# A change to a kernel

A Trainium2 kernel in raw Bass. Each change is traced through the code before it is run; then its result is given, and at the end why.

## The inputs

From the reference program:

~~~python
D_MODEL = 1024
BATCH = 1
SEQ = 256
DEPTH = 2
N_MIXERS = 2
WINDOWS = (128, 512, 2048)
DILATIONS = (1, 4, 16)
N_GROUPS = len(WINDOWS)
N_HEADS = 16
HEAD_DIM = D_MODEL // N_HEADS
ROPE_THETA = 10000.0
POOL_SIZES = (2, 4, 8, 16)
N_POOL_GROUPS = len(POOL_SIZES)
POOL_CH = D_MODEL // N_POOL_GROUPS
D_FF = ((8 * D_MODEL // 3 + 255) // 256) * 256
N_EXPERTS = 8
TOP_K = 2
D_FF_EXPERT = 7 * D_MODEL // 2
MOE_BLOCK = 256
RMS_EPS = 1e-6
MASK_VALUE = -1e30
kernel_name = 'hybrid_dilated_attn_pool_moe_trunk'
_drawn_inputs = setup_inputs
def setup_inputs(seed: int = 0) -> dict:
    key = jax.random.key(seed)
    ks = jax.random.split(key, 16)
    n_even = (DEPTH + 1) // 2
    n_odd = DEPTH // 2
    f32 = jnp.float32
    def nrm(k, shape, fan_in):
        return jax.random.normal(k, shape, f32) * (fan_in ** -0.5)
    def gain(k, shape):
        return 1.0 + 0.1 * jax.random.normal(k, shape, f32)
    return {
        'x': jax.random.normal(ks[0], (BATCH, SEQ, D_MODEL), f32),
        'mix_norm': gain(ks[1], (DEPTH, D_MODEL)),
        'ffn_norm': gain(ks[2], (DEPTH, D_MODEL)),
        'attn_w_qkv': nrm(ks[3], (n_even, D_MODEL, N_GROUPS * 3 * D_MODEL), D_MODEL),
        'attn_w_o': nrm(ks[4], (n_even, D_MODEL, D_MODEL), D_MODEL),
        'pool_w': nrm(ks[5], (n_odd, N_POOL_GROUPS, POOL_CH, POOL_CH), POOL_CH),
        'pool_scale': gain(ks[6], (n_odd, D_MODEL)),
        'dense_w_gate': nrm(ks[7], (n_even, D_MODEL, D_FF), D_MODEL),
        'dense_w_up': nrm(ks[8], (n_even, D_MODEL, D_FF), D_MODEL),
        'dense_w_down': nrm(ks[9], (n_even, D_FF, D_MODEL), D_FF),
        'moe_router': nrm(ks[10], (n_odd, D_MODEL, N_EXPERTS), D_MODEL),
        'moe_w_gate': nrm(ks[11], (n_odd, N_EXPERTS, D_MODEL, D_FF_EXPERT), D_MODEL),
        'moe_w_up': nrm(ks[12], (n_odd, N_EXPERTS, D_MODEL, D_FF_EXPERT), D_MODEL),
        'moe_w_down': nrm(ks[13], (n_odd, N_EXPERTS, D_FF_EXPERT, D_MODEL), D_FF_EXPERT),
        'final_norm': gain(ks[14], (D_MODEL,)),
    }
def setup_inputs(seed=0):
    import zlib
    import numpy as np
    out = dict(_drawn_inputs(seed))
    spreads = {}
    factors = {}
    for name, (base, spread) in spreads.items():
        noise = np.random.default_rng([zlib.crc32(name.encode()), seed]).standard_normal(out[name].shape)
        drawn = base * np.exp(spread * noise) if base else spread * noise
        out[name] = __import__('jax').numpy.asarray(drawn.astype(out[name].dtype))
    for name, factor in factors.items():
        out[name] = (out[name] * factor).astype(out[name].dtype)
    return out
~~~

## The kernel

This version passes the check below. Parts that the changes do not touch are left out, as marked.

~~~python
from contextlib import ExitStack
import concourse.bass as bass
from concourse import mybir
ALU = mybir.AluOpType
ACT = mybir.ActivationFunctionType
AX = mybir.AxisListType
F32 = mybir.dt.float32
F32R = mybir.dt.float32r
I32 = mybir.dt.int32
P = 128
SEQ = 256
TT = SEQ // P
D = 1024
KD = D // P
GROUPS = 3
HEADS = 16
HD = 64
QW = 256
QUARTERS = D // QW
QH = QW // HD
D_FF = 2816
FB = 256
N_FB = D_FF // FB
E = 8
D_FFE = 3584
EB = 512
N_EB = D_FFE // EB
POOL_SIZES = (2, 4, 8, 16)
PG = len(POOL_SIZES)
EPS = 1e-6
MASKED = -1e30
SCALE = HD ** -0.5
UNIT = 2048
RAW = 4
RING = 11
SPLIT = 3
N_QKV = QUARTERS * GROUPS * 3
U_WO = N_QKV
U_DENSE = U_WO + QUARTERS
U_POOL = U_DENSE + 3 * N_FB
U_MOE = U_POOL + 1
UE = 6 * N_EB
N_STEP = HEADS * TT // 2
DENSE_SEQ = []
# ... lines 45 to 49 left out
MOE_SEQ = []
# ... lines 51 to 55 left out
EXPERT_SLOT = [_j % RING for _j in range(2 * RING)]
# ... lines 57 to 59 left out
def slot_before(j):
    n = j - 1
    while EXPERT_SLOT[n % UE] != EXPERT_SLOT[j]:
        n -= 1
    return n
# ... lines 65 to 70 left out
PIECES = tuple((n, t) for n in range(2) for t in range(TT))
ORDER = []
# ... lines 73 to 89 left out
          ("piece", 12), ("piece", 13), ("split", U_WO + 4), ("piece", 14), ("turn x", 0), ("piece", 15),
          ("turn x", 1), ("split", U_WO + 5), ("split", U_WO + 6)]
START = 1
CONSTS = 16 * 5
SCATTER = ((0, 0, 7), (0, 1, 6), (1, 0, 3), (1, 1, 5))
def program(nc, x_in, ffn_norm, w_qkv, w_o, pool_w, pool_scale, w_gate, w_up, w_down,
            router, e_gate, e_up, e_down, final_norm, mask_in, cos_in, sin_in, ident_in, iota_in,
            before_in, poolmat_in, inv_count_in,
            gain_col_in, out):
    ctx = ExitStack()
    with ctx:
        def sb(name, shape, dt=F32, scope=ctx):
            return scope.enter_context(nc.sbuf_tensor(name, shape, dt))
        def sem(name):
            return ctx.enter_context(nc.semaphore(name))
# ... lines 105 to 111 left out
        hn = sb("hn", [P, TT, D], F32, twin)
        twin.close()
        hn_hi = sb("hn_hi", [P, TT, D], F32R)
        rows = sb("rows", [P, 3, D])
        gain_col = sb("gain_col", [P, 4, KD])
        ident = sb("ident", [P, P])
        iota = sb("iota", [P, SEQ])
        before = sb("before", [P, TT, SEQ])
# ... lines 120 to 125 left out
        gate_w = sb("gate_w", [P, TT, E])
        rank3 = sb("rank3", [P, 2, TT, E, E])
        inv_count = sb("inv_count", [P, TT, PG])
# ... lines 129 to 162 left out
        xg_hi = sb("xg_hi", [P, KD, P], F32R)
        xg_lo = sb("xg_lo", [P, KD, P], F32R)
        sg = sb("sg", [P, EB])
        h = sb("h", [P, EB])
        hT_hi = sb("hT_hi", [P, 4, P], F32R)
        hT_lo = sb("hT_lo", [P, 4, P], F32R)
        pick = sb("pick", [P, TT, P], F32R)
        place = sb("place", [P, SEQ], F32R)
        def hidden_T(b):
            if b < N_EB - 1:
                return hT_hi, hT_lo
            return [half[:, EB:2 * EB].rearrange("p (k s) -> p k s", k=4) for half in (y_hi, y_lo)]
# ... lines 175 to 178 left out
        ps = [ctx.enter_context(nc.psum_tensor(f"bank{n}", [P, 512], F32)) for n in range(8)]
# ... lines 180 to 184 left out
        first_hi_ready, first_lo_ready, y_first_ready = sem("first_hi_ready"), sem("first_lo_ready"), sem("y_first_ready")
        hi_ready, lo_ready, unit_used = sem("hi_ready"), sem("lo_ready"), sem("unit_used")
        ss_ready, var_ready, std_ready = sem("ss_ready"), sem("var_ready"), sem("std_ready")
        ss1_ready, hT1_ready = sem("ss1_ready"), sem("hT1_ready")
        rstd_ready, hn_ready = sem("rstd_ready"), sem("hn_ready")
# ... lines 190 to 208 left out
        overs_summed, routed, tie_ready = sem("overs_summed"), sem("routed"), sem("tie_ready")
        pick_ready, gather_ready = sem("pick_ready"), sem("gather_ready")
        xg_hi_ready, xg_lo_ready = sem("xg_hi_ready"), sem("xg_lo_ready")
        silu_ready, h_ready, htr_ready = sem("silu_ready"), sem("h_ready"), sem("htr_ready")
        hT_hi_ready, hT_lo_ready = sem("hT_hi_ready"), sem("hT_lo_ready")
        place_tr, place_ready = sem("place_tr"), sem("place_ready")
        y_hi_ready, y_lo_ready = sem("y_hi_ready"), sem("y_lo_ready")
        scatter_ready, x_added, out_stored = sem("scatter_ready"), sem("x_added"), sem("out_stored")
        block = ctx.enter_context(nc.Block())
        def unit_source(u):
            if u < U_WO:
                c, g, part = u // 9, u % 9 // 3, u % 3
                n = (g * 3 + part) * D + c * QW
                return w_qkv[0, :, n:n + QW].rearrange("(k p) n -> p k n", p=P)
            if u < U_DENSE:
                n = (u - U_WO) * QW
                return w_o[0, n:n + QW, :].rearrange("(k p) n -> p k n", p=P)
            if u < U_POOL:
                kind, b = DENSE_SEQ[u - U_DENSE]
                if kind == "down":
                    return w_down[0, b * FB:(b + 1) * FB, :].rearrange("(k p) n -> p k n", p=P)
                w = w_gate if kind == "gate" else w_up
                return w[0, :, b * FB:(b + 1) * FB].rearrange("(k p) n -> p k n", p=P)
            return pool_w[0].rearrange("g (k p) n -> p (g k) n", p=P)
# ... lines 233 to 244 left out
        def home(u, i=0):
            if u < U_MOE:
                return raw[:, u % RAW, :], raw_landed[u % RAW], 16 * (u // RAW + 1)
            e, j = divmod(u - U_MOE, UE)
            before, uses = ring_uses(j)
            slot = EXPERT_SLOT[j]
            return ring[slot], ring_landed[slot], 16 * (before + 1 + uses * e) + 16 * uses * i
        def split_hi(act, u, i=0):
            where, landed, value = home(u, i)
            act.wait_ge(landed, value)
            if u >= SPLIT:
                act.wait_ge(unit_used, u + 1 - SPLIT + UE * i)
            nc.scalar.activation(w_hi[:, u % SPLIT, :], where, ACT.Copy).then_inc(hi_ready, 1)
        def split_lo(dve, u, i=0):
            dve.wait_ge(hi_ready, u + 1 + UE * i)
            nc.vector.tensor_tensor(w_lo[:, u % SPLIT, :], home(u, i)[0],
                                    w_hi[:, u % SPLIT, :].bitcast(F32), ALU.subtract).then_inc(lo_ready, 1)
# ... lines 262 to 268 left out
        def split_last_lo(dve, u, i, round_):
            where = home(u, i)[0]
            for half, ready in ((0, first_lo_ready), (1, lo_ready)):
                if half == 0:
                    dve.wait_ge(first_hi_ready, round_)
                else:
                    dve.wait_ge(hi_ready, u + 1 + UE * i)
                c = slice(half * UNIT // 2, (half + 1) * UNIT // 2)
                nc.vector.tensor_tensor(w_lo[:, u % SPLIT, c], where[:, c], w_hi[:, u % SPLIT, c].bitcast(F32),
                                        ALU.subtract).then_inc(ready, 1)
        def rstd(m, t):
            return stat[:, m, 6 + t:7 + t]
        def halves(u, at, n):
            return w_hi[:, u % SPLIT, at:at + n], w_lo[:, u % SPLIT, at:at + n]
        def product(bank, hi, lo, w, start, stop):
            nc.tensor.matmul(bank, hi, w[0], start=start, stop=False)
            nc.tensor.matmul(bank, hi, w[1], start=False, stop=False)
            return nc.tensor.matmul(bank, lo, w[0], start=False, stop=stop)
# ... lines 287 to 290 left out
        def _(sp):
            def load(src, home):
                where, landed, _value = home
                sp.dma_start(where.rearrange("p (k n) -> p k n", k=src.shape[1]), src).then_inc(landed, 16)
            sp.dma_start(ident[:, :], ident_in).then_inc(ident_landed, 16)
            sp.dma_start(x[:, :, :], x_in.rearrange("(t p) d -> p t d", p=P)).then_inc(x_landed, 16)
            for u in range(U_MOE):
                if u >= RAW:
                    sp.wait_ge(lo_ready, u - RAW + 1)
                load(unit_source(u), home(u))
            sp.wait_ge(o_ready, N_STEP)
            late = {7: (unit_used, U_POOL),
                    8: (tr_ready, 12),
                    9: (logits_ready, 1),
                    10: (hnsplit_lo, TT)}
            for j in range(UE):
                if j in late:
                    sp.wait_ge(*late[j])
                elif j >= RING:
                    sp.wait_ge(lo_ready, U_MOE + slot_before(j) + 1)
                elif j >= 3:
                    sp.wait_ge(lo_ready, U_MOE - RAW + j - 3 + 1)
                load(expert_source(j, 0), home(U_MOE + j))
            def expert(i, e):
                for j in range(UE):
                    sp.wait_ge(lo_ready, U_MOE + slot_before(j) + 1 + i * UE)
                    load(expert_source(j, e), home(U_MOE + j, i))
            with sp.Fori(1, E) as e:
                expert(e, e)
            sp.wait_ge(routed, 1)
            more = sp.value_load(over_i[0:1, 0:1], min_val=0, max_val=1)
            with sp.If(more != 0):
                with sp.Fori(0, E) as e:
                    expert(e + E, e)
            with sp.Else():
                sp.nop()
            for q in range(2 * TT):
                t, n = q // 2, q % 2
                cols = slice(n * 512, (n + 1) * 512)
                sp.wait_ge(hn_ready, TT + q + 1)
                sp.dma_start(out[t * P:(t + 1) * P, cols], hn[:, t, cols]).then_inc(out_stored, 16)
            sp.wait_ge(out_stored, 16 * 2 * TT)
        @block.gpsimd
        def _(pool):
            nc.gpsimd.memset(spare[:, 0:1], 1.0).then_inc(tie_ready, 1)
            nc.gpsimd.memset(ones[:, :], 1.0).then_inc(tie_ready, 1)
            for e in range(E):
                if e:
                    nc.gpsimd.memset(tie[:, e, 0:e], 1.0).then_inc(tie_ready, 1)
                nc.gpsimd.memset(tie[:, e, e:E], 0.0).then_inc(tie_ready, 1)
            for n in range(N_QKV * 2 // 3):
                pool.wait_ge(rope_read, n + 1)
                c, g, part = n // (2 * GROUPS), n // 2 % GROUPS, n % 2
                if c >= 2:
                    pool.wait_ge(scores_ready, 4 * (c - 1))
                nc.gpsimd.tensor_tensor(qkT[:, c % 2, part, g].rearrange("p a t -> p (a t)"), roped[:, n % 2],
                                        rot[:, n % 2], ALU.add).then_inc(rope_ready, 1)
            pool.wait_ge(o_ready, N_STEP)
            pool.dma_start(poolmat_in_f32[:, :, :, :].rearrange("p g t n -> p (g t) n"),
                           poolmat_in.rearrange("g (t p) n -> p (g t) n", p=P)).then_inc(late_landed, 16)
            pool.dma_start(inv_count[:, :, :], inv_count_in.rearrange("(t p) g -> p t g", p=P)).then_inc(late_landed, 16)
            pool.dma_start(router_sb[:, :, :], router[0].rearrange("(k p) e -> p k e", p=P)).then_inc(late_landed, 16)
            for t in range(TT):
                pool.wait_ge(hnsplit_hi, t + 1)
                nc.gpsimd.tensor_tensor(a_lo[:, t * D:(t + 1) * D], hn[:, t, :], a_hi[:, t * D:(t + 1) * D].bitcast(F32),
                                        ALU.subtract).then_inc(hnsplit_lo, 1)
        MEMSETS = 2 * E + 1
        @block.scalar
        def _(act):
            act.dma_start(gain_col[:, :, :], gain_col_in.rearrange("p (m k) -> p m k", m=4)).then_inc(gains_landed, 16)
            def load_table(func, n=0):
                nc.scalar.activation(spare[:, 1 + n:2 + n], spare[:, 0:1], func)
            def squares(m):
                nc.scalar.activation(hn[:, 0, :], x[:, 0, :], ACT.Square, accum_out=stat[:, m, 0:1]).then_inc(ss_ready, 1)
            def root(m):
                act.wait_ge(var_ready, m + 1)
                nc.scalar.activation(stat[:, m, 4:4 + TT], stat[:, m, 2:2 + TT], ACT.Sqrt).then_inc(std_ready, 1)
# ... lines 368 to 371 left out
            def split_all(m, turns):
                for k in range(KD):
                    if k % 2 == 0:
                        act.wait_ge(tr_ready, turns + k // 2 + 1)
                    split_turned(m, k)
# ... lines 377 to 387 left out
            squares(0)
            root(0)
            for dst, src in ((iota[:, :], iota_in),
                             (before[:, :, :], before_in.rearrange("(t p) d -> p t d", p=P)),
                             (rows[:, 0, :], pool_scale[0:1, :].to_broadcast([P, D])),
                             (rows[:, 1, :], ffn_norm[1:2, :].to_broadcast([P, D])),
                             (rows[:, 2, :], final_norm.rearrange("(a n) -> a n", a=1).to_broadcast([P, D]))):
# ... lines 395 to 482 left out
            for t in range(TT):
                act.wait_ge(hn_ready, t + 1)
                nc.scalar.activation(a_hi[:, t * D:(t + 1) * D], hn[:, t, :], ACT.Copy).then_inc(hnsplit_hi, 1)
            act.wait_ge(shifted_ready, 1)
            nc.scalar.activation(route[:, :, 2, :], route[:, :, 1, :], ACT.Exp).then_inc(weights_exp, 1)
            split_hi(act, U_MOE + 2)
            def gather(g):
                for n in range(2):
                    act.wait_ge(gather_ready, 4 * g + 2 * n + 1)
                    nc.scalar.activation(xg_hi[:, 4 * n:4 * n + 4, :],
                                         ps[(3, 5)[n]][:, :].rearrange("p (k s) -> p k s", k=4), ACT.Copy)\
                        .then_inc(xg_hi_ready, 1)
            def expert(i, last):
                at = U_MOE + i * UE
                load_table(ACT.Silu, 1)
                for j, (kind, b, half) in enumerate(MOE_SEQ):
                    if kind == "up" and half == 0:
                        act.wait_ge(unit_used, at + j)
                        act.wait_ge(h_ready, START + i * N_EB + b)
                        nc.scalar.activation(sg[:, :], ps[2 + b % 2][:, :], ACT.Silu).then_inc(silu_ready, 1)
                    if half == 1 and (kind == "gate" and b or kind == "down" and b == N_EB - 2):
                        d = b - 1 if kind == "gate" else b + 1
                        act.wait_ge(htr_ready, START + i * N_EB + d + 1)
                        nc.scalar.activation(hidden_T(d)[0][:, :, :], ps[6][:, :].rearrange("p (k s) -> p k s", k=4), ACT.Copy)\
                            .then_inc(hT_hi_ready, 1)
                    if (kind, b, half) == ("up", 1, 1):
                        act.wait_ge(place_tr, i + 1)
                        nc.scalar.activation(place[:, :], ps[7][:, 0:SEQ], ACT.Copy).then_inc(place_ready, 1)
                    if last and j + 2 == UE - 1:
                        split_last_hi(act, U_MOE + UE - 1, i)
                    elif j and (j + 2 < UE or not last):
                        split_hi(act, U_MOE + j + 2, i)
                for n in range(2):
                    if last and n == 0:
                        act.wait_ge(y_first_ready, (i + 1) // E)
                    else:
                        act.wait_ge(unit_used, at + UE)
                    nc.scalar.activation(y_hi[:, n * 512:(n + 1) * 512], ps[n][:, :], ACT.Copy)\
                        .then_inc(y_hi_ready, 1)
                if not last:
                    gather(i + 1)
                    split_hi(act, U_MOE + UE + 2, i)
            def round_of_experts(first):
                gather(first)
                with act.Fori(0, E - 1) as e:
                    expert(e + first, False)
                expert(first + E - 1, True)
                load_table(ACT.Sqrt, 2 if first else 0)
                act.wait_ge(x_added, START + 4 * (first + E))
            round_of_experts(0)
            act.wait_ge(routed, 1)
# ... lines 534 to 545 left out
        def _(dve):
            dve.wait_ge(tie_ready, MEMSETS)
            def squares(m):
                nc.vector.tensor_tensor_reduce(out=hn[:, 1, :], in0=x[:, 1, :], in1=x[:, 1, :], scale=1.0, scalar=0.0,
                                               op0=ALU.mult, op1=ALU.add, accum_out=stat[:, m, 1:2])\
                    .then_inc(ss1_ready, 1)
# ... lines 552 to 572 left out
            def split_all(m, before_these):
                split_turned(m, before_these, range(KD))
# ... lines 575 to 705 left out
                .then_inc(router_ready, 1)
            split_all(2, 2 * KD + QUARTERS)
            dve.wait_ge(consts_landed, CONSTS)
            for q, (n, t) in enumerate(PIECES):
                if n == 0:
                    dve.wait_ge(pooled, 1)
                else:
                    dve.wait_ge(unit_used, U_POOL + 1)
                for g in (2 * n, 2 * n + 1):
                    c = slice(g * 256, (g + 1) * 256)
# ... lines 716 to 761 left out
            def pick_slots(i, first):
                shift = 0 if first == 0 else P
                for t in range(TT):
                    nc.vector.tensor_scalar(pick[:, t, :], iota[:, shift:shift + P], posm[:, t, bass.ds(i - first, 1)],
                                            None, ALU.is_equal).then_inc(pick_ready, 1)
            def gather(g):
                for n in range(2):
                    dve.wait_ge(gather_ready, 4 * g + 2 * n + 2)
                    nc.vector.tensor_copy(xg_lo[:, 4 * n:4 * n + 4, :],
                                          ps[(2, 4)[n]][:, :].rearrange("p (k s) -> p k s", k=4)).then_inc(xg_lo_ready, 1)
            def expert(i, first, last):
                at = U_MOE + i * UE
                for j, (kind, b, half) in enumerate(MOE_SEQ):
                    if j and MOE_SEQ[j - 1][0] == "up" and MOE_SEQ[j - 1][2] == 1:
                        d = MOE_SEQ[j - 1][1] + i * N_EB
                        dve.wait_ge(unit_used, at + j)
                        dve.wait_ge(silu_ready, d + 1)
                        dve.wait_ge(htr_ready, START + d)
                        nc.vector.tensor_tensor(h[:, :], sg[:, :], ps[4 + MOE_SEQ[j - 1][1] % 2][:, :], ALU.mult)\
                            .then_inc(h_ready, 1)
                    if half == 1 and (kind == "gate" and b or kind == "down" and b == N_EB - 2):
                        d = b - 1 if kind == "gate" else b + 1
                        dve.wait_ge(hT_hi_ready, i * N_EB + d + 1)
                        h_hi, h_lo = hidden_T(d)
                        nc.vector.tensor_tensor(h_lo[:, :, :], ps[6][:, :].rearrange("p (k s) -> p k s", k=4),
                                                h_hi[:, :, :].bitcast(F32), ALU.subtract).then_inc(hT_lo_ready, 1)
                    if (kind, b, half) == ("gate", 3, 0) and not last:
                        dve.wait_ge(place_tr, i + 1)
                        pick_slots(i + 1, first)
                    if last and j + 2 == UE - 1:
                        split_last_lo(dve, U_MOE + UE - 1, i, (i + 1) // E)
                    elif j and (j + 2 < UE or not last):
                        split_lo(dve, U_MOE + j + 2, i)
                for n in range(2):
                    dve.wait_ge(y_hi_ready, 2 * i + n + 1)
                    cols = slice(n * 512, (n + 1) * 512)
                    nc.vector.tensor_tensor(y_lo[:, cols], ps[n][:, :], y_hi[:, cols].bitcast(F32), ALU.subtract)\
                        .then_inc(y_lo_ready, 1)
                if not last:
                    gather(i + 1)
                for q, (n, t, bank) in enumerate(SCATTER):
                    dve.wait_ge(scatter_ready, 4 * i + q + 1)
                    cols = x[:, t, n * 512:(n + 1) * 512]
                    nc.vector.scalar_tensor_tensor(cols, ps[bank][:, :], gate_w[:, t, bass.ds(i - first, 1)], cols,
                                                   ALU.mult, ALU.add).then_inc(x_added, 1)
                if not last:
                    split_lo(dve, U_MOE + UE + 2, i)
            def round_of_experts(first):
                if first:
                    pick_slots(first, first)
                else:
                    split_lo(dve, U_MOE + 1)
                gather(first)
                if not first:
                    split_lo(dve, U_MOE + 2)
                if not first:
                    dve.wait_ge(overs_summed, 1)
                    nc.vector.tensor_scalar(over_i[:, :], ps[7][:, 0:1], 1.0, None, ALU.min).then_inc(routed, 1)
                with dve.Fori(0, E - 1) as e:
                    expert(e + first, first, False)
                expert(first + E - 1, first, True)
                dve.wait_ge(x_added, START + 4 * (first + E))
            for counter in (h_ready, hT_lo_ready, x_added, y_lo_ready):
                dve.sem_inc(counter, START)
# ... lines 826 to 847 left out
        def _(pe):
# ... lines 849 to 1058 left out
            def gather(g):
                for n in range(2):
                    for src, bank in ((a_hi, ps[(3, 5)[n]]), (a_lo, ps[(2, 4)[n]])):
                        for q in range(4):
                            for t in range(TT):
                                c = t * D + (4 * n + q) * P
                                last = nc.tensor.matmul(bank[:, q * P:(q + 1) * P], src[:, c:c + P],
                                                        pick[:, t, :], start=t == 0, stop=t == TT - 1)
                        last.then_inc(gather_ready, 1)
            def turn_hidden(i, b):
                pe.wait_ge(h_ready, START + i * N_EB + b + 1)
                pe.wait_ge(hT_lo_ready, START + i * N_EB + b)
                if b == 0:
                    pe.wait_ge(x_added, START + 4 * i)
                for q in range(4):
                    last = nc.tensor.transpose(ps[6][:, q * P:(q + 1) * P], h[:, q * P:(q + 1) * P], ident[:, :])
                last.then_inc(htr_ready, 1)
            def expert(i, last_one):
                at = U_MOE + i * UE
                for j, (kind, b, half) in enumerate(MOE_SEQ):
                    u = U_MOE + j
                    if kind == "gate" and b == 0:
                        pe.wait_ge(xg_hi_ready, 2 * i + half + 1)
                        pe.wait_ge(xg_lo_ready, 2 * i + half + 1)
                    if kind == "gate" and half == 0:
                        if b == 1:
                            pe.wait_ge(x_added, START + 4 * i)
                        elif b:
                            pe.wait_ge(h_ready, START + i * N_EB + b - 1)
                    if kind == "down" and half == 0:
                        pe.wait_ge(hT_lo_ready, START + i * N_EB + b + 1)
                        if b == 0:
                            pe.wait_ge(y_lo_ready, START + 2 * i)
                    in_parts = last_one and j == UE - 1
                    if in_parts:
                        pe.wait_ge(first_lo_ready, (i + 1) // E)
                    else:
                        pe.wait_ge(lo_ready, at + j + 1)
                    if kind == "down":
                        h_hi, h_lo = hidden_T(b)
                        for k in range(2):
                            if in_parts and k:
                                pe.wait_ge(lo_ready, at + j + 1)
                            for n in range(2):
                                first = b == 0 and half == 0 and k == 0
                                final = b == N_EB - 1 and half == 1 and k == 1
                                last = product(ps[n][:, :], h_hi[:, 2 * half + k, :], h_lo[:, 2 * half + k, :],
                                               halves(u, k * D + n * 512, 512), first, final)
                                if in_parts and k and n == 0:
                                    last.then_inc(y_first_ready, 1)
                    else:
                        bank = ps[(2 if kind == "gate" else 4) + b % 2]
                        for k in range(4):
                            q = 4 * half + k
                            last = product(bank[:, :], xg_hi[:, q, :], xg_lo[:, q, :], halves(u, k * 512, 512),
                                           q == 0, q == KD - 1)
                    last.then_inc(unit_used, 1)
                    if kind == "gate" and half == 0 and b:
                        turn_hidden(i, b - 1)
                    if (kind, b, half) == ("up", 1, 0):
                        pe.wait_ge(x_added, START + 4 * i)
                        for t in range(TT):
                            last = nc.tensor.transpose(ps[7][:, t * P:(t + 1) * P], pick[:, t, :].bitcast(F32), ident[:, :])
                        last.then_inc(place_tr, 1)
                    if (kind, b, half) == ("down", N_EB - 2, 0):
                        turn_hidden(i, N_EB - 1)
                if not last_one:
                    pe.wait_ge(pick_ready, TT * (i + 2))
                    gather(i + 1)
                pe.wait_ge(place_ready, i + 1)
                for q, (n, t, bank) in enumerate(SCATTER):
                    if t == 0:
                        pe.wait_ge(y_lo_ready, START + 2 * i + n + 1)
                    if q == 2 and not last_one:
                        pe.wait_ge(xg_hi_ready, 2 * i + 4)
                    cols = slice(n * 512, (n + 1) * 512)
                    nc.tensor.matmul(ps[bank][:, :], place[:, t * P:(t + 1) * P], y_hi[:, cols], start=True, stop=False)
                    nc.tensor.matmul(ps[bank][:, :], place[:, t * P:(t + 1) * P], y_lo[:, cols], start=False, stop=True)\
                        .then_inc(scatter_ready, 1)
            def round_of_experts(first):
                pe.wait_ge(pick_ready, TT * (first + 1))
                if first:
                    pe.wait_ge(x_added, START + 4 * first)
                pe.wait_ge(hnsplit_hi, TT)
                pe.wait_ge(hnsplit_lo, TT)
                gather(first)
                if not first:
                    pe.wait_ge(over_ready, 1)
                    nc.tensor.matmul(ps[7][:, 0:1], ones[:, :], over[:, 0:1], start=True, stop=True)\
                        .then_inc(overs_summed, 1)
                with pe.Fori(0, E - 1) as e:
                    expert(e + first, False)
                expert(first + E - 1, True)
            pe.sem_inc(htr_ready, START)
            round_of_experts(0)
            pe.wait_ge(routed, 1)
# ... lines 1155 to 1160 left out
def shape_constants():
# ... lines 1162 to 1169 left out
        rows = slice(t * P, (t + 1) * P)
# ... lines 1171 to 1177 left out
    inv_count = np.zeros((SEQ, PG), np.float32)
# ... lines 1179 to 1183 left out
    ident = np.eye(P, dtype=np.float32)
    iota = np.tile(np.arange(SEQ, dtype=np.float32), (P, 1))
    before = np.triu(np.ones((SEQ, SEQ), np.float32), 1)
    return order, dict(mask_in=mask, cos_in=cos, sin_in=sin, ident_in=ident, iota_in=iota,
                       before_in=before, poolmat_in=pool, inv_count_in=inv_count)
INPUTS = ("x", "mix_norm", "ffn_norm", "attn_w_qkv", "attn_w_o", "pool_w", "pool_scale", "dense_w_gate",
          "dense_w_up", "dense_w_down", "moe_router", "moe_w_gate", "moe_w_up", "moe_w_down", "final_norm")
def kernel(**inputs):
# ... lines 1192 to 1203 left out
    args = [nc.dram_tensor(f"in_{name}", a.shape, mb.dt.from_np(a.dtype), kind="ExternalInput").ap()
            for name, a in arrays.items()]
    args.append(nc.dram_tensor("out_0", (SEQ, D), F32, kind="ExternalOutput").ap())
# ... lines 1207 to 1212 left out
~~~

## The check

Each version is built for the chip and then run in the instruction-level simulator with its race detector on. The run must end, and the outputs must be finite and agree with the reference within bounds. A version can fail by a data race, a semaphore race, a deadlock, NaN or inf, wrong values, a read of memory that it has not written, or a refusal by the build. The simulator fills memory that was never written with NaN and refuses most reads of bytes that still belong to an earlier tile.

## Change 1, to the kernel above

~~~diff
--- before.py
+++ after.py
@@ -7,6 +7,7 @@
 F32 = mybir.dt.float32
 F32R = mybir.dt.float32r
 I32 = mybir.dt.int32
+U32 = mybir.dt.uint32
 P = 128
 SEQ = 256
 TT = SEQ // P
@@ -90,11 +91,12 @@
           ("piece", 12), ("piece", 13), ("split", U_WO + 4), ("piece", 14), ("turn x", 0), ("piece", 15),
           ("turn x", 1), ("split", U_WO + 5), ("split", U_WO + 6)]
 START = 1
-CONSTS = 16 * 5
+CONSTS = 16 * 6
+EMPTY = SEQ
 SCATTER = ((0, 0, 7), (0, 1, 6), (1, 0, 3), (1, 1, 5))
 def program(nc, x_in, ffn_norm, w_qkv, w_o, pool_w, pool_scale, w_gate, w_up, w_down,
             router, e_gate, e_up, e_down, final_norm, mask_in, cos_in, sin_in, ident_in, iota_in,
-            before_in, poolmat_in, inv_count_in,
+            before_in, poolmat_in, inv_count_in, token_in,
             gain_col_in, out):
     ctx = ExitStack()
     with ctx:
@@ -168,6 +170,11 @@
         hT_lo = sb("hT_lo", [P, 4, P], F32R)
         pick = sb("pick", [P, TT, P], F32R)
         place = sb("place", [P, SEQ], F32R)
+        picked = rows[:, 0, :]
+        token_f32 = sb("token_f32", [P, TT, 2])
+        token = sb("token", [P, TT, 2], F32R)
+        row_of = sb("row_of", [P, 1], U32)
+        hn_rows = nc.dram_tensor("hn_rows", (SEQ + 1, D), F32, kind="Internal").ap()
         def hidden_T(b):
             if b < N_EB - 1:
                 return hT_hi, hT_lo
@@ -213,7 +220,10 @@
         hT_hi_ready, hT_lo_ready = sem("hT_hi_ready"), sem("hT_lo_ready")
         place_tr, place_ready = sem("place_tr"), sem("place_ready")
         y_hi_ready, y_lo_ready = sem("y_hi_ready"), sem("y_lo_ready")
+        token_ready, row_sum_ready, row_of_ready = sem("token_ready"), sem("row_sum_ready"), sem("row_of_ready")
+        empty_stored, rows_stored, picked_landed, picked_tr = sem("empty_stored"), sem("rows_stored"), sem("picked_landed"), sem("picked_tr")
         scatter_ready, x_added, out_stored = sem("scatter_ready"), sem("x_added"), sem("out_stored")
+        MEMSETS = 2 * E + 2
         block = ctx.enter_context(nc.Block())
         def unit_source(u):
             if u < U_WO:
@@ -276,6 +286,8 @@
                 c = slice(half * UNIT // 2, (half + 1) * UNIT // 2)
                 nc.vector.tensor_tensor(w_lo[:, u % SPLIT, c], where[:, c], w_hi[:, u % SPLIT, c].bitcast(F32),
                                         ALU.subtract).then_inc(ready, 1)
+        def gathers_before(g):
+            return 0 if isinstance(g, int) and g == 0 else g - E + 1
         def rstd(m, t):
             return stat[:, m, 6 + t:7 + t]
         def halves(u, at, n):
@@ -295,6 +307,10 @@
             sp.dma_start(ident[:, :], ident_in).then_inc(ident_landed, 16)
             sp.dma_start(x[:, :, :], x_in.rearrange("(t p) d -> p t d", p=P)).then_inc(x_landed, 16)
             for u in range(U_MOE):
+                if u == RAW:
+                    sp.wait_ge(tie_ready, MEMSETS)
+                    for n in range(2):
+                        sp.dma_start(hn_rows[EMPTY:EMPTY + 1, n * EB:(n + 1) * EB], sg[0:1, :]).then_inc(empty_stored, 16)
                 if u >= RAW:
                     sp.wait_ge(lo_ready, u - RAW + 1)
                 load(unit_source(u), home(u))
@@ -310,6 +326,10 @@
                     sp.wait_ge(lo_ready, U_MOE + slot_before(j) + 1)
                 elif j >= 3:
                     sp.wait_ge(lo_ready, U_MOE - RAW + j - 3 + 1)
+                if j == RING - 1:
+                    sp.wait_ge(hn_ready, TT)
+                    sp.dma_start(hn_rows[0:SEQ, :].rearrange("(t p) d -> p t d", p=P), hn[:, :, :]).then_inc(rows_stored, 16)
+                    sp.wait_ge(rows_stored, 16)
                 load(expert_source(j, 0), home(U_MOE + j))
             def expert(i, e):
                 for j in range(UE):
@@ -334,6 +354,7 @@
         def _(pool):
             nc.gpsimd.memset(spare[:, 0:1], 1.0).then_inc(tie_ready, 1)
             nc.gpsimd.memset(ones[:, :], 1.0).then_inc(tie_ready, 1)
+            nc.gpsimd.memset(sg[:, :], 0.0).then_inc(tie_ready, 1)
             for e in range(E):
                 if e:
                     nc.gpsimd.memset(tie[:, e, 0:e], 1.0).then_inc(tie_ready, 1)
@@ -354,7 +375,14 @@
                 pool.wait_ge(hnsplit_hi, t + 1)
                 nc.gpsimd.tensor_tensor(a_lo[:, t * D:(t + 1) * D], hn[:, t, :], a_hi[:, t * D:(t + 1) * D].bitcast(F32),
                                         ALU.subtract).then_inc(hnsplit_lo, 1)
-        MEMSETS = 2 * E + 1
+            pool.wait_ge(empty_stored, 32)
+            pool.wait_ge(rows_stored, 16)
+            for e in range(1, E):
+                pool.wait_ge(row_of_ready, e)
+                if e > 1:
+                    pool.wait_ge(picked_tr, 2 * (e - 1))
+                nc.gpsimd.indirect_dma_start(picked, None, hn_rows[:, :],
+                                             bass.IndirectOffsetOnAxis(ap=row_of[:, 0:1], axis=0)).then_inc(picked_landed, 16)
         @block.scalar
         def _(act):
             act.dma_start(gain_col[:, :, :], gain_col_in.rearrange("p (m k) -> p m k", m=4)).then_inc(gains_landed, 16)
@@ -388,6 +416,7 @@
             squares(0)
             root(0)
             for dst, src in ((iota[:, :], iota_in),
+                             (token_f32[:, :, :], token_in.rearrange("(t p) c -> p t c", p=P)),
                              (before[:, :, :], before_in.rearrange("(t p) d -> p t d", p=P)),
                              (rows[:, 0, :], pool_scale[0:1, :].to_broadcast([P, D])),
                              (rows[:, 1, :], ffn_norm[1:2, :].to_broadcast([P, D])),
@@ -486,13 +515,15 @@
             act.wait_ge(shifted_ready, 1)
             nc.scalar.activation(route[:, :, 2, :], route[:, :, 1, :], ACT.Exp).then_inc(weights_exp, 1)
             split_hi(act, U_MOE + 2)
+            def gathered_hi(n):
+                nc.scalar.activation(xg_hi[:, 4 * n:4 * n + 4, :],
+                                     ps[(3, 5)[n]][:, :].rearrange("p (k s) -> p k s", k=4), ACT.Copy)\
+                    .then_inc(xg_hi_ready, 1)
             def gather(g):
                 for n in range(2):
-                    act.wait_ge(gather_ready, 4 * g + 2 * n + 1)
-                    nc.scalar.activation(xg_hi[:, 4 * n:4 * n + 4, :],
-                                         ps[(3, 5)[n]][:, :].rearrange("p (k s) -> p k s", k=4), ACT.Copy)\
-                        .then_inc(xg_hi_ready, 1)
-            def expert(i, last):
+                    act.wait_ge(gather_ready, 4 * gathers_before(g) + 2 * n + 1)
+                    gathered_hi(n)
+            def expert(i, last, by_rows):
                 at = U_MOE + i * UE
                 load_table(ACT.Silu, 1)
                 for j, (kind, b, half) in enumerate(MOE_SEQ):
@@ -508,6 +539,10 @@
                     if (kind, b, half) == ("up", 1, 1):
                         act.wait_ge(place_tr, i + 1)
                         nc.scalar.activation(place[:, :], ps[7][:, 0:SEQ], ACT.Copy).then_inc(place_ready, 1)
+                    if by_rows and not last and j >= UE - 2:
+                        n = j - (UE - 2)
+                        act.wait_ge(picked_tr, 2 * i + n + 1)
+                        gathered_hi(n)
                     if last and j + 2 == UE - 1:
                         split_last_hi(act, U_MOE + UE - 1, i)
                     elif j and (j + 2 < UE or not last):
@@ -520,13 +555,15 @@
                     nc.scalar.activation(y_hi[:, n * 512:(n + 1) * 512], ps[n][:, :], ACT.Copy)\
                         .then_inc(y_hi_ready, 1)
                 if not last:
-                    gather(i + 1)
+                    if not by_rows:
+                        gather(i + 1)
                     split_hi(act, U_MOE + UE + 2, i)
+            act.wait_ge(empty_stored, 32)
             def round_of_experts(first):
                 gather(first)
                 with act.Fori(0, E - 1) as e:
-                    expert(e + first, False)
-                expert(first + E - 1, True)
+                    expert(e + first, False, first == 0)
+                expert(first + E - 1, True, first == 0)
                 load_table(ACT.Sqrt, 2 if first else 0)
                 act.wait_ge(x_added, START + 4 * (first + E))
             round_of_experts(0)
@@ -706,6 +743,7 @@
                 .then_inc(router_ready, 1)
             split_all(2, 2 * KD + QUARTERS)
             dve.wait_ge(consts_landed, CONSTS)
+            nc.vector.tensor_copy(token[:, :, :], token_f32[:, :, :]).then_inc(token_ready, 1)
             for q, (n, t) in enumerate(PIECES):
                 if n == 0:
                     dve.wait_ge(pooled, 1)
@@ -764,13 +802,25 @@
                 for t in range(TT):
                     nc.vector.tensor_scalar(pick[:, t, :], iota[:, shift:shift + P], posm[:, t, bass.ds(i - first, 1)],
                                             None, ALU.is_equal).then_inc(pick_ready, 1)
+            def picked_lo(i, n):
+                dve.wait_ge(xg_hi_ready, 2 * (i + 1) + n + 1)
+                nc.vector.tensor_tensor(xg_lo[:, 4 * n:4 * n + 4, :],
+                                        ps[(3, 5)[n]][:, :].rearrange("p (k s) -> p k s", k=4),
+                                        xg_hi[:, 4 * n:4 * n + 4, :].bitcast(F32), ALU.subtract).then_inc(xg_lo_ready, 1)
             def gather(g):
                 for n in range(2):
-                    dve.wait_ge(gather_ready, 4 * g + 2 * n + 2)
+                    dve.wait_ge(gather_ready, 4 * gathers_before(g) + 2 * n + 2)
                     nc.vector.tensor_copy(xg_lo[:, 4 * n:4 * n + 4, :],
                                           ps[(2, 4)[n]][:, :].rearrange("p (k s) -> p k s", k=4)).then_inc(xg_lo_ready, 1)
+            def add_scattered(i, first, q):
+                n, t, bank = SCATTER[q]
+                dve.wait_ge(scatter_ready, 4 * i + q + 1)
+                cols = x[:, t, n * 512:(n + 1) * 512]
+                nc.vector.scalar_tensor_tensor(cols, ps[bank][:, :], gate_w[:, t, bass.ds(i - first, 1)], cols,
+                                               ALU.mult, ALU.add).then_inc(x_added, 1)
             def expert(i, first, last):
                 at = U_MOE + i * UE
+                by_rows = first == 0 and not last
                 for j, (kind, b, half) in enumerate(MOE_SEQ):
                     if j and MOE_SEQ[j - 1][0] == "up" and MOE_SEQ[j - 1][2] == 1:
                         d = MOE_SEQ[j - 1][1] + i * N_EB
@@ -788,24 +838,29 @@
                     if (kind, b, half) == ("gate", 3, 0) and not last:
                         dve.wait_ge(place_tr, i + 1)
                         pick_slots(i + 1, first)
+                    if (kind, b, half) == ("up", 4, 0) and by_rows:
+                        dve.wait_ge(row_sum_ready, i + 1)
+                        nc.vector.tensor_scalar(row_of[:, :], ps[7][:, SEQ:SEQ + 1], float(EMPTY), None, ALU.add)\
+                            .then_inc(row_of_ready, 1)
+                    if by_rows and j >= UE - 2:
+                        picked_lo(i, j - (UE - 2))
                     if last and j + 2 == UE - 1:
                         split_last_lo(dve, U_MOE + UE - 1, i, (i + 1) // E)
-                    elif j and (j + 2 < UE or not last):
+                    elif j >= 3 and (j + 2 < UE or not last):
                         split_lo(dve, U_MOE + j + 2, i)
                 for n in range(2):
                     dve.wait_ge(y_hi_ready, 2 * i + n + 1)
                     cols = slice(n * 512, (n + 1) * 512)
                     nc.vector.tensor_tensor(y_lo[:, cols], ps[n][:, :], y_hi[:, cols].bitcast(F32), ALU.subtract)\
                         .then_inc(y_lo_ready, 1)
-                if not last:
+                if not last and not by_rows:
                     gather(i + 1)
-                for q, (n, t, bank) in enumerate(SCATTER):
-                    dve.wait_ge(scatter_ready, 4 * i + q + 1)
-                    cols = x[:, t, n * 512:(n + 1) * 512]
-                    nc.vector.scalar_tensor_tensor(cols, ps[bank][:, :], gate_w[:, t, bass.ds(i - first, 1)], cols,
-                                                   ALU.mult, ALU.add).then_inc(x_added, 1)
                 if not last:
                     split_lo(dve, U_MOE + UE + 2, i)
+                for q in range(len(SCATTER)):
+                    add_scattered(i, first, q)
+                    if q % 2 and not last:
+                        split_lo(dve, U_MOE + UE + 3 + q // 2, i)
             def round_of_experts(first):
                 if first:
                     pick_slots(first, first)
@@ -817,6 +872,8 @@
                 if not first:
                     dve.wait_ge(overs_summed, 1)
                     nc.vector.tensor_scalar(over_i[:, :], ps[7][:, 0:1], 1.0, None, ALU.min).then_inc(routed, 1)
+                for j in range(3, 5):
+                    split_lo(dve, U_MOE + first * UE + j)
                 with dve.Fori(0, E - 1) as e:
                     expert(e + first, first, False)
                 expert(first + E - 1, first, True)
@@ -1073,68 +1130,94 @@
                 for q in range(4):
                     last = nc.tensor.transpose(ps[6][:, q * P:(q + 1) * P], h[:, q * P:(q + 1) * P], ident[:, :])
                 last.then_inc(htr_ready, 1)
-            def expert(i, last_one):
+            def turn_picked(i):
+                pe.wait_ge(picked_landed, 16 * (i + 1))
+                for n in range(2):
+                    for q in range(4):
+                        c = (4 * n + q) * P
+                        last = nc.tensor.transpose(ps[(3, 5)[n]][:, q * P:(q + 1) * P], picked[:, c:c + P], ident[:, :])
+                    last.then_inc(picked_tr, 1)
+            def unit(i, j, last_one, by_rows):
                 at = U_MOE + i * UE
-                for j, (kind, b, half) in enumerate(MOE_SEQ):
-                    u = U_MOE + j
-                    if kind == "gate" and b == 0:
-                        pe.wait_ge(xg_hi_ready, 2 * i + half + 1)
-                        pe.wait_ge(xg_lo_ready, 2 * i + half + 1)
-                    if kind == "gate" and half == 0:
-                        if b == 1:
-                            pe.wait_ge(x_added, START + 4 * i)
-                        elif b:
-                            pe.wait_ge(h_ready, START + i * N_EB + b - 1)
-                    if kind == "down" and half == 0:
-                        pe.wait_ge(hT_lo_ready, START + i * N_EB + b + 1)
-                        if b == 0:
-                            pe.wait_ge(y_lo_ready, START + 2 * i)
-                    in_parts = last_one and j == UE - 1
-                    if in_parts:
-                        pe.wait_ge(first_lo_ready, (i + 1) // E)
-                    else:
-                        pe.wait_ge(lo_ready, at + j + 1)
-                    if kind == "down":
-                        h_hi, h_lo = hidden_T(b)
-                        for k in range(2):
-                            if in_parts and k:
-                                pe.wait_ge(lo_ready, at + j + 1)
-                            for n in range(2):
-                                first = b == 0 and half == 0 and k == 0
-                                final = b == N_EB - 1 and half == 1 and k == 1
-                                last = product(ps[n][:, :], h_hi[:, 2 * half + k, :], h_lo[:, 2 * half + k, :],
-                                               halves(u, k * D + n * 512, 512), first, final)
-                                if in_parts and k and n == 0:
-                                    last.then_inc(y_first_ready, 1)
-                    else:
-                        bank = ps[(2 if kind == "gate" else 4) + b % 2]
-                        for k in range(4):
-                            q = 4 * half + k
-                            last = product(bank[:, :], xg_hi[:, q, :], xg_lo[:, q, :], halves(u, k * 512, 512),
-                                           q == 0, q == KD - 1)
-                    last.then_inc(unit_used, 1)
-                    if kind == "gate" and half == 0 and b:
-                        turn_hidden(i, b - 1)
-                    if (kind, b, half) == ("up", 1, 0):
+                kind, b, half = MOE_SEQ[j]
+                u = U_MOE + j
+                if kind == "gate" and b == 0:
+                    pe.wait_ge(xg_hi_ready, 2 * i + half + 1)
+                    pe.wait_ge(xg_lo_ready, 2 * i + half + 1)
+                if kind == "gate" and half == 0:
+                    if b == 1:
                         pe.wait_ge(x_added, START + 4 * i)
-                        for t in range(TT):
-                            last = nc.tensor.transpose(ps[7][:, t * P:(t + 1) * P], pick[:, t, :].bitcast(F32), ident[:, :])
-                        last.then_inc(place_tr, 1)
-                    if (kind, b, half) == ("down", N_EB - 2, 0):
-                        turn_hidden(i, N_EB - 1)
-                if not last_one:
+                    elif b:
+                        pe.wait_ge(h_ready, START + i * N_EB + b - 1)
+                if kind == "down" and half == 0:
+                    pe.wait_ge(hT_lo_ready, START + i * N_EB + b + 1)
+                    if b == 0:
+                        pe.wait_ge(y_lo_ready, START + 2 * i)
+                in_parts = last_one and j == UE - 1
+                if in_parts:
+                    pe.wait_ge(first_lo_ready, (i + 1) // E)
+                else:
+                    pe.wait_ge(lo_ready, at + j + 1)
+                if kind == "down":
+                    h_hi, h_lo = hidden_T(b)
+                    for k in range(2):
+                        if in_parts and k:
+                            pe.wait_ge(lo_ready, at + j + 1)
+                        for n in range(2):
+                            first = b == 0 and half == 0 and k == 0
+                            final = b == N_EB - 1 and half == 1 and k == 1
+                            last = product(ps[n][:, :], h_hi[:, 2 * half + k, :], h_lo[:, 2 * half + k, :],
+                                           halves(u, k * D + n * 512, 512), first, final)
+                            if in_parts and k and n == 0:
+                                last.then_inc(y_first_ready, 1)
+                else:
+                    bank = ps[(2 if kind == "gate" else 4) + b % 2]
+                    for k in range(4):
+                        q = 4 * half + k
+                        last = product(bank[:, :], xg_hi[:, q, :], xg_lo[:, q, :], halves(u, k * 512, 512),
+                                       q == 0, q == KD - 1)
+                last.then_inc(unit_used, 1)
+                if kind == "gate" and half == 0 and b:
+                    turn_hidden(i, b - 1)
+                if (kind, b, half) == ("up", 1, 0):
+                    pe.wait_ge(x_added, START + 4 * i)
+                    for t in range(TT):
+                        last = nc.tensor.transpose(ps[7][:, t * P:(t + 1) * P], pick[:, t, :].bitcast(F32), ident[:, :])
+                    last.then_inc(place_tr, 1)
+                if (kind, b, half) == ("gate", 4, 0) and by_rows:
                     pe.wait_ge(pick_ready, TT * (i + 2))
-                    gather(i + 1)
+                    pe.wait_ge(token_ready, 1)
+                    pe.wait_ge(place_ready, i + 1)
+                    for t in range(TT):
+                        last = nc.tensor.matmul(ps[7][:, SEQ:SEQ + 2], pick[:, t, :], token[:, t, :],
+                                                start=t == 0, stop=t == TT - 1)
+                    last.then_inc(row_sum_ready, 1)
+                if (kind, b, half) == ("up", N_EB - 1, 1) and by_rows:
+                    turn_picked(i)
+                if (kind, b, half) == ("down", N_EB - 2, 0):
+                    turn_hidden(i, N_EB - 1)
+            def scatter(i, last_one):
                 pe.wait_ge(place_ready, i + 1)
                 for q, (n, t, bank) in enumerate(SCATTER):
                     if t == 0:
                         pe.wait_ge(y_lo_ready, START + 2 * i + n + 1)
                     if q == 2 and not last_one:
                         pe.wait_ge(xg_hi_ready, 2 * i + 4)
+                        pe.wait_ge(xg_lo_ready, 2 * i + 4)
                     cols = slice(n * 512, (n + 1) * 512)
                     nc.tensor.matmul(ps[bank][:, :], place[:, t * P:(t + 1) * P], y_hi[:, cols], start=True, stop=False)
                     nc.tensor.matmul(ps[bank][:, :], place[:, t * P:(t + 1) * P], y_lo[:, cols], start=False, stop=True)\
                         .then_inc(scatter_ready, 1)
+            def expert(i, first, last_one):
+                by_rows = first == 0 and not last_one
+                for j in range(1, UE):
+                    unit(i, j, last_one, by_rows)
+                if not last_one:
+                    if not by_rows:
+                        pe.wait_ge(pick_ready, TT * (i + 2))
+                        gather(i + 1)
+                    unit(i + 1, 0, False, False)
+                scatter(i, last_one)
             def round_of_experts(first):
                 pe.wait_ge(pick_ready, TT * (first + 1))
                 if first:
@@ -1146,9 +1229,10 @@
                     pe.wait_ge(over_ready, 1)
                     nc.tensor.matmul(ps[7][:, 0:1], ones[:, :], over[:, 0:1], start=True, stop=True)\
                         .then_inc(overs_summed, 1)
+                unit(first, 0, False, False)
                 with pe.Fori(0, E - 1) as e:
-                    expert(e + first, False)
-                expert(first + E - 1, True)
+                    expert(e + first, first, False)
+                expert(first + E - 1, first, True)
             pe.sem_inc(htr_ready, START)
             round_of_experts(0)
             pe.wait_ge(routed, 1)
@@ -1184,8 +1268,9 @@
     ident = np.eye(P, dtype=np.float32)
     iota = np.tile(np.arange(SEQ, dtype=np.float32), (P, 1))
     before = np.triu(np.ones((SEQ, SEQ), np.float32), 1)
+    token = np.repeat(np.arange(SEQ, dtype=np.float32)[:, None] - EMPTY, 2, axis=1)
     return order, dict(mask_in=mask, cos_in=cos, sin_in=sin, ident_in=ident, iota_in=iota,
-                       before_in=before, poolmat_in=pool, inv_count_in=inv_count)
+                       before_in=before, poolmat_in=pool, inv_count_in=inv_count, token_in=np.ascontiguousarray(token))
 INPUTS = ("x", "mix_norm", "ffn_norm", "attn_w_qkv", "attn_w_o", "pool_w", "pool_scale", "dense_w_gate",
           "dense_w_up", "dense_w_down", "moe_router", "moe_w_gate", "moe_w_up", "moe_w_down", "final_norm")
 def kernel(**inputs):
~~~

### Trace

1. Hunks in order.
- Constants: `U32`; `CONSTS` 80 to 96; `EMPTY = 256`; a `token_in` argument.
- Buffers: `picked` is `rows[:, 0, :]`; new `token_f32`, `token`, `row_of`, DRAM `hn_rows` (257 x 1024).
- Semaphores: seven new ones; `MEMSETS` becomes 18 and moves up.
- SP: two stores of zeros from `sg`, one store of `hn` at j = 10.
- Pool: memset of `sg`; seven indirect gathers into `picked`.
- ACT: one more constant load; `gathered_hi` at j = 40, 41; a wait on `empty_stored`.
- DVE: token copy, `row_of`, `picked_lo`, splits 3 and 4 moved ahead, scatter adds after split UE+2.
- PE: row sum in bank 7, `turn_picked` in banks 3 and 5, unit 0 of the next expert before the scatter.
- Host: `token` holds t - 256, in two columns.

2. Counts at the start. Pool memsets: spare 1, ones 1, sg 1, tie 1 + 7*2 = 15, total 18 = 2*8+2. The constant list had five entries and now has six, 96. The dict appends `token_in` after `inv_count_in`, as the signature does; how `kernel` appends `gain_col_in` is left out.

3. Do the zeros reach row 256? SP waits `tie_ready` 18, then stores `sg[0:1, :]` to columns 0..511 and 512..1023, 32 in all. ACT waits `empty_stored` 32 before its first Silu into `sg`. Pool waits 32 before gathering. Whether `sg` shares bytes with an attention-phase buffer depends on allocation lines left out; its printed allocation uses the default scope, and no printed line shows an overlap.

4. Is `hn` intact when stored? `late[10]` waits `hnsplit_lo` TT before slot 10 is loaded. The store comes after that wait and after `hn_ready` TT, and `sp.wait_ge(rows_stored, 16)` precedes the load. If slot 10 reuses the bytes of `hn`, the order still protects them. Slot 10 apart, later users of `hn` belong to the final norm, after all experts. Pool waits `rows_stored` 16, the full count that the Trainium skill's DMA page requires before a dependent DMA.

5. Row numbers. For i = 0, DVE at gate 3 half 0 waits `place_tr` 1 and writes pick for expert 1, so `pick_ready` is 4 = TT*(0+2). PE at gate 4 half 0 waits that, `token_ready`, and `place_ready` 1, then accumulates `ps[7][:, 256:258]` over t = 0, 1. ACT has finished reading bank 7 by then. A slot holding token 37 sums to -219; adding 256 gives 37. An empty slot gives 256. Integers up to 256 and the ones are small enough to lose nothing. DVE at up 4 half 0 waits `row_sum_ready` 1 and writes `row_of`. One PSUM input, SBUF output, immediate scalar: legal.

6. Bank 7 afterwards. Could scatter q = 0 overwrite it before `row_of` is read? PE passes `picked_landed` 16*(i+1) first, which follows Pool's wait on `row_of_ready`, which follows the DVE read. Ordered. The next `row_of` write follows a row sum that PE issues after that landing, so the offsets are not rewritten during a gather.

7. The gather. Pool e = 1 waits `row_of_ready` 1; e = 4 waits 4 and `picked_tr` 6; e = 7 waits 7 and `picked_tr` 12. PE's transposes of the preceding row set are then finished, and only one gather is in flight, so each multiple of 16 has one meaning. Rows 0..256 are within 257. `picked` replaces the pool scale; its DVE readers are left out, but they would precede `row_of_ready` on that strict FIFO queue.

8. Banks 3 and 5 in `turn_picked`. Their last contents are gate 5 and up 5. `turn_hidden(i, 5)` after gate 6 half 0 waits `h_ready` 1+7i+6, and that product needed the Silu, so both reads are done. Gate 6 and up 6 use banks 2 and 4. `xg_hi` is overwritten only after `picked_tr`, issued behind the last up unit; matmuls complete in program order per the Trainium skill's TensorE page. The order of `MOE_SEQ` is left out; 42 units, the `hidden_T` triggers and the waits fit gate, up, then the previous down, with down 6 last.

9. `xg` counts. gather(0) gives `xg_hi_ready` 2. For i = 0 ACT at j = 40, 41 waits `picked_tr` 1, 2 and brings it to 3, 4. DVE waits 2*1+n+1 = 3, 4 and subtracts hi from the same bank. For i = 3 the values are 9, 10; for i = 6, 15, 16. PE unit(i+1, 0) waits 2(i+1)+1: 3 at i = 0. Scatter q = 2 into bank 3 waits both counters at 2i+4, so both readers are done with banks 3 and 5.

10. Do the moved splits form a cycle? At the start DVE waits for hi of unit 3; ACT produces it at j = 1 after `unit_used` of unit 0; PE runs unit 0 before its loop, needing only lo 0. Unit 4 waits for ACT j = 2, which needs units 0 and 1 used; lo 1 exists. Then DVE j = 3 makes lo 5. Between experts: lo 42, 43 at j = 40, 41, then 44, scatter adds 0 and 1, 45, adds 2 and 3, 46. Hi 45 needs unit 42 used, which PE runs before the scatter. Hi 46 needs unit 43, which PE runs after all eight scatter matmuls; none of them waits on `x_added`, and DVE waits only after finishing adds 2 and 3. No cycle. The next expert begins at j = 3 with split 5, so no unit is doubled or missed.

11. Unit(i+1, 0) ahead of the scatter writes bank 2, whose gate 6 was consumed before `turn_hidden(i, 6)` passed `h_ready`. Scatter uses banks 7, 6, 3, 5, all different. ACT's `unit_used` at+UE for y is a lower bound and remains sufficient. Readers of the scatter banks are protected by the kept `x_added` waits at gate 1, up 1 and `turn_hidden(i, 0)`.

12. `turn_picked` might stall PE for ever? It waits on Pool, which needs `row_of_ready` from DVE at up 4 half 0; that DVE step needs only PE's gate 4 row sum. ACT and DVE reach their picked waits at j = 40, after PE's transposes become possible. Clear.

13. Second round. `gathers_before(8)` = 1, giving 4*1, right after the single gather of round one; g = 9 gives 2. In the by-gather form unit(i+1, 0) waits `xg_lo_ready` for half 0, which frees bank 2. The splits of its units 0 to 2 are in lines left out; the added splits 3 and 4 follow the gather, in order.

14. Last expert. i = 7 has `last` true: no row sum, no picked waits, and Pool stops at e = 7. `split_last_lo` still comes at j = 39. The final `x_added` is 1+4*8 = 33.

15. Space grows by 36 bytes per partition plus padding. The total cannot be formed.

16. Weighing: no printed line shows a fault. The riskiest new access is the indirect gather into `picked` with `row_of`, closed by `row_of_ready`, `picked_tr` 2(e-1) and `picked_landed`. What remains open is the early memset of `sg` against unseen overlays. A pass is the forecast.

Verdict before the run: it passes the check (chance of passing: 77 in 100).

### Result

The version passed the check. It also gave the right result on a Trainium2 chip.

## Why change 1 passed

A near version failed with a data race:

~~~text
RaceCondition: Single-core race (core 0)
WRITE(sg) without proper synchronization with prior op READ(sg) that updates rows_stored to 48, but this WRITE only waited on rows_stored >= 0. The prior op is SDMA packets on HWDGE queue of SP (qSPDynamicHW) engines 0 (#88 on engine 0).
Prior Instruction I-221 :  SP DMACopy out=[dt.float32@hn_rows_set+262656:[[512, 1], [1, 512]]] in=[dt.float32@sg_set:[[512, 1], [1, 512]]] queue=qSPDynamicHW mode=Copy oob_is_err=True cce_op=AluOpType.bypass single_packet=False ant_dge_precooked=True  update:S[rows_stored]+=16
[cut]
~~~

From that version to this one (the hunks that bear on the fault; 2 others are left out):

~~~diff
--- before.py
+++ after.py
@@ -308,4 +308,8 @@
             sp.dma_start(x[:, :, :], x_in.rearrange("(t p) d -> p t d", p=P)).then_inc(x_landed, 16)
             for u in range(U_MOE):
+                if u == RAW:
+                    sp.wait_ge(tie_ready, MEMSETS)
+                    for n in range(2):
+                        sp.dma_start(hn_rows[EMPTY:EMPTY + 1, n * EB:(n + 1) * EB], sg[0:1, :]).then_inc(empty_stored, 16)
                 if u >= RAW:
                     sp.wait_ge(lo_ready, u - RAW + 1)
@@ -326,8 +330,5 @@
                     sp.wait_ge(hn_ready, TT)
                     sp.dma_start(hn_rows[0:SEQ, :].rearrange("(t p) d -> p t d", p=P), hn[:, :, :]).then_inc(rows_stored, 16)
-                    sp.wait_ge(tie_ready, MEMSETS)
-                    for n in range(2):
-                        sp.dma_start(hn_rows[EMPTY:EMPTY + 1, n * EB:(n + 1) * EB], sg[0:1, :]).then_inc(rows_stored, 16)
-                    sp.wait_ge(rows_stored, 16 * 3)
+                    sp.wait_ge(rows_stored, 16)
                 load(expert_source(j, 0), home(U_MOE + j))
             def expert(i, e):
@@ -557,4 +559,5 @@
                         gather(i + 1)
                     split_hi(act, U_MOE + UE + 2, i)
+            act.wait_ge(empty_stored, 32)
             def round_of_experts(first):
                 gather(first)
~~~

The most fragile place is `sg`, which now has two roles. Pool zeroes it, SP stores `sg[0:1, :]` twice into row 256 of `hn_rows`, and ACT later overwrites it with `nc.scalar.activation(sg[:, :], ..., ACT.Silu)`. A DMA reads its source until it completes, so the overwriting engine must itself be ordered after that completion.

The near version issued both zero stores at j = 10 with `.then_inc(rows_stored, 16)`. SP waited for `rows_stored` 48, but the added ACT wait was absent. The message reports the pair, though its line for the writer is cut; the code points to ACT's Silu. I-221 reads `sg` and raises `rows_stored` to 48, while the write to `sg` waited only for `rows_stored >= 0`. Offset 262656 is 256*1024 + 512, the second half of the zero row.

Here the stores come at `u == RAW` on their own semaphore, and `act.wait_ge(empty_stored, 32)` stands before `round_of_experts(0)`, ahead of every printed Silu into `sg`. Two stores give 32, so the wait needs both complete. The rule that a DMA's full count must arrive before its effects are relied on is the Trainium skill's, on its DMA page. The unordered read and write of `sg` are the message's; that ACT is the writer follows from the code and the added wait.

The pass also fits the other orderings: `row_of_ready`, `picked_tr` and `picked_landed` order each gather, and scatter q = 2 waits for both `xg` counters. Removing either of these was not run.

The trace in hindsight. The forecast was right. Step 3 decided the point that the near version breaks: it counts 32 and places ACT's wait before the printed Silu, though step 16 ranked the gather as the riskier access. Steps 5 to 7, 9 and 10 close the remaining ordering with correct counts. 

Steps 3, 7, 8 and 13 touched left-out lines: the `sg` overlay, the readers of the pool scale, the order of `MOE_SEQ`, and the splits of the second round. The simulator pass settles the `sg` overlay and the pool-scale readers for the run made. It does not show that the second round was executed.

To carry over. When an existing buffer becomes the source of an added DMA, check that the engine that next overwrites it is itself ordered after that DMA's completion. Waits for the same count on the issuing queue or on the consumer of the stored data do not order that overwrite by themselves.
